# A change to a kernel

A Trainium2 kernel in raw Bass. Each change is traced through the code before it is run; then its result is given, and at the end why.

## The inputs

From the reference program:

~~~python
D_MODEL = 1024
BATCH = 1
SEQ = 256
DEPTH = 2
HEAD_DIM = 64
SB_HEADS = (3 * D_MODEL) // (8 * HEAD_DIM)
FOX_HEADS = (3 * D_MODEL) // (8 * HEAD_DIM)
SB_DIM = SB_HEADS * HEAD_DIM
FOX_DIM = FOX_HEADS * HEAD_DIM
POOL_WINDOWS = (2, 4, 8, 16)
POOL_DIM = D_MODEL // 4
POOL_GROUP = POOL_DIM // len(POOL_WINDOWS)
MIX_DIM = SB_DIM + FOX_DIM + POOL_DIM
SPLIT_POINTS = [SB_DIM, 2 * SB_DIM, 3 * SB_DIM,
                3 * SB_DIM + FOX_DIM, 3 * SB_DIM + 2 * FOX_DIM, 3 * SB_DIM + 3 * FOX_DIM,
                3 * SB_DIM + 3 * FOX_DIM + FOX_HEADS]
C_IN = 3 * SB_DIM + 3 * FOX_DIM + FOX_HEADS + POOL_DIM
Q_BLOCK = 128
MEM_LEN = 256
XA_HEADS = 4
XA_HEAD_DIM = D_MODEL // XA_HEADS
D_FF = ((8 * D_MODEL // 3 + 255) // 256) * 256
N_EXPERTS = 8
TOP_K = 2
MOE_BLOCK = 256
N_DENSE = (DEPTH + 1) // 2
N_MOE = DEPTH // 2
EPS = 1e-6
kernel_name = 'hymba_sb_fox_pool_moe_trunk'
_drawn_inputs = setup_inputs
def setup_inputs(seed: int = 0) -> dict:
    key = jax.random.key(seed)
    ks = jax.random.split(key, 26)
    f32 = jnp.float32
    def nrm(k, shape, fan_in):
        return jax.random.normal(k, shape, f32) * (fan_in ** -0.5)
    def gain(k, shape):
        return 1.0 + 0.05 * jax.random.normal(k, shape, f32)
    return {
        'x': jax.random.normal(ks[0], (BATCH, SEQ, D_MODEL), f32),
        'mem': jax.random.normal(ks[1], (BATCH, MEM_LEN, D_MODEL), f32),
        'mix_norm_pre': gain(ks[2], (DEPTH, D_MODEL)),
        'mix_norm_post': gain(ks[3], (DEPTH, D_MODEL)),
        'w_in': nrm(ks[4], (DEPTH, D_MODEL, C_IN), D_MODEL),
        'b_forget': 2.0 + 0.5 * jax.random.normal(ks[5], (DEPTH, FOX_HEADS), f32),
        'pool_w': nrm(ks[6], (DEPTH, len(POOL_WINDOWS), POOL_GROUP, POOL_GROUP), POOL_GROUP),
        'pool_scale': 1.0 + 0.1 * jax.random.normal(ks[7], (DEPTH, POOL_DIM), f32),
        'w_out': nrm(ks[8], (DEPTH, MIX_DIM, D_MODEL), MIX_DIM),
        'xa_norm_pre': gain(ks[9], (DEPTH, D_MODEL)),
        'xa_norm_post': gain(ks[10], (DEPTH, D_MODEL)),
        'mem_norm': gain(ks[11], (DEPTH, D_MODEL)),
        'xa_wq': nrm(ks[12], (DEPTH, D_MODEL, D_MODEL), D_MODEL),
        'xa_wkv': nrm(ks[13], (DEPTH, D_MODEL, 2 * D_MODEL), D_MODEL),
        'xa_wo': nrm(ks[14], (DEPTH, D_MODEL, D_MODEL), D_MODEL),
        'ffn_norm_pre': gain(ks[15], (DEPTH, D_MODEL)),
        'ffn_norm_post': gain(ks[16], (DEPTH, D_MODEL)),
        'dense_w_gate': nrm(ks[17], (N_DENSE, D_MODEL, D_FF), D_MODEL),
        'dense_w_up': nrm(ks[18], (N_DENSE, D_MODEL, D_FF), D_MODEL),
        'dense_w_down': nrm(ks[19], (N_DENSE, D_FF, D_MODEL), D_FF),
        'router_w': nrm(ks[20], (N_MOE, D_MODEL, N_EXPERTS), D_MODEL),
        'moe_w_gate': nrm(ks[21], (N_MOE, N_EXPERTS, D_MODEL, D_FF), D_MODEL),
        'moe_w_up': nrm(ks[22], (N_MOE, N_EXPERTS, D_MODEL, D_FF), D_MODEL),
        'moe_w_down': nrm(ks[23], (N_MOE, N_EXPERTS, D_FF, D_MODEL), D_FF),
    }
def setup_inputs(seed=0):
    import zlib
    import numpy as np
    out = dict(_drawn_inputs(seed))
    spreads = {}
    factors = {}
    for name, (base, spread) in spreads.items():
        noise = np.random.default_rng([zlib.crc32(name.encode()), seed]).standard_normal(out[name].shape)
        drawn = base * np.exp(spread * noise) if base else spread * noise
        out[name] = __import__('jax').numpy.asarray(drawn.astype(out[name].dtype))
    for name, factor in factors.items():
        out[name] = (out[name] * factor).astype(out[name].dtype)
    return out
~~~

## The kernel

This version passes the check below. Parts that the changes do not touch are left out, as marked.

~~~python
from contextlib import ExitStack, nullcontext
import numpy as np
import concourse.bass as bass
from concourse import mybir
ALU = mybir.AluOpType
ACT = mybir.ActivationFunctionType
AX_X = mybir.AxisListType.X
F32 = mybir.dt.float32
F32R = mybir.dt.float32r
I32 = mybir.dt.int32
U32 = mybir.dt.uint32
P = 128
D = 1024
SEQ = 256
DEPTH = 2
KT = D // P
TT = SEQ // P
HD = 64
HEADS = 6
MIX = HEADS * HD
# ... lines 21 to 24 left out
FFC = 256
STEPS = FF // FFC
FPS = FFC // P
EXPERTS = 8
WINDOWS = (2, 4, 8, 16)
PAD = WINDOWS[-1]
SMALL_DMAS = 2 + DEPTH * len(WINDOWS)
HALF = 512
BANKS = 8
LOW = -1.0e30
# ... lines 35 to 40 stand in the diff
PIECES = 30
MIXER = 3 * STEPS
HALF_BLOCK = P // 2
WIDE = 2 * FFC
# ... lines 45 to 66 left out
def splits(layer, name):
    return name in SPLIT_STAGES and (layer, name) != (DEPTH - 1, "ffT")
def movers():
    who = [0]
    for layer in range(DEPTH):
        who += [1 if splits(layer, name) or name in NORMED else (i + 1) % 2 for name, i in ORDER]
# ... lines 73 to 81 stand in the diff
TOTAL = C_MOE + MIXER * EXPERTS
def of_step(s):
# ... lines 84 to 90 left out
def lay_out(given):
    pieces = np.zeros((TOTAL, P, PIECE), np.float32)
# ... lines 93 to 95 left out
    for layer in range(DEPTH):
# ... lines 97 to 100 left out
        sb, forgetting = w_in[:, 2 * MIX:3 * MIX], w_in[:, 5 * MIX:6 * MIX]
# ... lines 102 to 105 left out
        at = slice(n * FFC, (n + 1) * FFC)
# ... lines 107 to 145 left out
def build(nc, a, out, consts_dram):
    with ExitStack() as ctx:
        def sb(name, shape, dt=F32):
            return ctx.enter_context(nc.sbuf_tensor(name, shape, dt))
        def sem(name):
            return ctx.enter_context(nc.semaphore(name))
        banks = ctx.enter_context(nc.psum_tensor("banks", [P, BANKS, HALF], F32))
        raw = sb("raw", [P, RAW, PIECE])
        w_high = sb("w_high", [P, SPLIT, PIECE], F32R)
        w_low = sb("w_low", [P, SPLIT, PIECE], F32R)
# ... lines 156 to 162 stand in the diff
        gcols = sb("gcols", [P, G_ROWS])
        stats = sb("stats", [P, 3, 2 * NORMS * DEPTH])
# ... lines 165 to 190 stand in the diff
        def low_rows(half, columns):
            return (eT, eT_low)[half][:, 0:columns // P, P:2 * P]
        def in_blocks(t):
            return t.rearrange("p (g n) -> p g n", n=P)
        def view(t, at, *dims):
            n = int(np.prod(dims))
            flat = t[:, at:at + n]
            if len(dims) == 1:
                return flat
            if len(dims) == 2:
                return flat.rearrange("p (a b) -> p a b", a=dims[0])
            return flat.rearrange("p (a b c) -> p a b c", a=dims[0], b=dims[1])
# ... lines 203 to 230 left out
        gpost = phase[:, 8192:9216]
# ... lines 232 to 267 left out
        consts_in = sem("consts_in")
# ... lines 269 to 274 left out
        gpost_in = sem("gpost_in")
        raw_in = [sem(f"raw_in{s}") for s in range(RAW)]
        high_ready = sem("high_ready")
        low_ready = sem("low_ready")
# ... lines 279 to 288 left out
        gained = sem("gained")
# ... lines 290 to 293 left out
        h_ready = sem("h_ready")
# ... lines 295 to 300 left out
        sb_scored, sb_soft, sb_kept, sb_summed, sb_logw, sb_wt, sb_out, sb_high, sb_mix = (
            sem(f"sb_{n}") for n in ("scored", "soft", "kept", "summed", "logw", "wt", "out", "high", "mix"))
# ... lines 303 to 324 left out
        def tile(layer, stage, i=0):
# ... lines 326 to 340 left out
        def wait_used(eng, layer, c, r):
# ... lines 342 to 350 left out
            if p >= PIECES or not isinstance(r, int) or r:
                eng.wait_ge(mixed, r * RAW + (c - SPLIT - before_mixer(layer) + 1))
        def weights(at, *dims):
            return view(w_high[:, at, :], 0, *dims), view(w_low[:, at, :], 0, *dims)
# ... lines 355 to 358 left out
        def split_tile(layer, stage, i):
            src = banks[:, tile(layer, stage, i) % BANKS, :]
# ... lines 361 to 364 left out
            for j in range(2):
                d = 2 * i + j
                g = GAIN_OF[stage] + KT * layer + d
                high, low = (mix_high, mix_low) if stage == "xaT" else (x_high, x_low)
                parts.append((high[:, d, :], src[:, j * SEQ:(j + 1) * SEQ], gcols[:, g:g + 1], low[:, d, :]))
            return parts
        def plain_tile(move, layer, stage, i):
            src = banks[:, tile(layer, stage, i) % BANKS, 0:SEQ]
# ... lines 373 to 393 left out
        c_moe = C_MOE
        def width(s):
            return of_step(s) * FFC
        def wait_mixed(eng, c):
            eng.wait_ge(mixed, MIXER + (c - c_moe + 1))
# ... lines 399 to 450 left out
        def blocks_of(s):
            return width(s) // P
        def bank_wide(half, s, j):
            return 4 + j + (half * blocks_of(s) if s == WIDE_STEPS - 1 else 0)
        def taken_at(e, half, s, j):
# ... lines 456 to 462 stand in the diff
        def decay_rows(h, at):
            first_row = HD - HD * (h % 2) + at
            return slice(first_row, first_row + HEADS)
# ... lines 466 to 469 left out
        def halves_of_output(dst, blocks):
# ... lines 471 to 476 stand in the diff
        @block.sync
        def _(sp):
            for t in range(TT):
                sp.dma_start(h_res[:, t, :], a["x"][0, t * P:(t + 1) * P, :]).then_inc(x_in[t], 16)
            sp.dma_start(cst[:, 0:C_FIRST], consts_dram[:, 0:C_FIRST]).then_inc(ident_in, 16)
            def load_gpost(layer, q):
                if q == 0:
                    sp.wait_ge(sb_mix, PAIRS * (layer + 1))
                    sp.wait_ge(fox_mix, PAIRS * (layer + 1))
                else:
                    sp.wait_ge(h_ready, TT * (3 * layer + q))
                name = ("mix_norm_post", "xa_norm_post", "ffn_norm_post")[q]
                sp.dma_start(gpost, a[name][layer:layer + 1, :].to_broadcast([P, D])).then_inc(gpost_in, 16)
            def load(c, r=0, n=None):
                if c >= RAW:
                    sp.wait_ge(low_ready, r * RAW + (c - RAW + 1))
                src = a["pieces"][bass.ds(n + c, 1), :, :].rearrange("o p n -> p (o n)") if n is not None else a["pieces"][c]
                sp.dma_start(raw[:, c % RAW, :], src).then_inc(raw_in[c % RAW], 16)
            def mixer(c):
                load(c)
                load(c + 1)
                with sp.Fori(0, (STEPS - 1) // 2) as n:
                    for j in range(6):
                        load(c + 2 + j, n, n * 6)
                load(c + MIXER - 1)
# ... lines 502 to 508 stand in the diff
                    if p == 26:
# ... lines 510 to 512 left out
                if layer == 0:
                    mixer(c)
                else:
                    for c in range(C_MOE, TOTAL):
                        load(c)
                load_gpost(layer, 2)
            sp.wait_ge(out_done, TT * 16)
        @block.gpsimd
        def _(pool):
            steps = [0]
# ... lines 523 to 526 left out
            pool.dma_start(w_forget[:, :, :, :], a["forget"]).then_inc(forget_in, 16)
            pool.dma_start(bias_f[0:HEADS, :], a["bias"]).then_inc(small_in, 16)
            pool.dma_start(router[:, :, :], a["router"]).then_inc(small_in, 16)
            chain(pool.memset(poolw[:, :, :, :], 0.0))
            for layer in range(DEPTH):
                for g in range(len(WINDOWS)):
                    r0 = 64 * (g % 2)
# ... lines 534 to 540 stand in the diff
                    for t in (fox_q, fox_k):
                        chain(pool.memset(t[own_rows(1 - odd), odd:HEADS:2, :], 0.0))
                for h in range(HEADS):
                    at = decay_rows(h, 32)
                    chain(pool.tensor_scalar(fox_q[at, h, :], ones[at, :], ident[at, at.start + h:at.start + h + 1], None,
                                             ALU.mult))
# ... lines 547 to 569 left out
            pool.wait_ge(xa_mix, XH * DEPTH)
            pool.dma_start(gpre, a["ffn_norm_pre"][last:last + 1, :].to_broadcast([P, D])).then_inc(gpre_in, 16)
# ... lines 572 to 582 left out
            def places(e):
                pool.wait_ge(gathered, KT * e)
                for t in range(TT):
                    pool.tensor_scalar(place[:, t, :], iota, rank[:, t, e:e + 1], chosen[:, t, e:e + 1],
                                       ALU.is_equal, ALU.mult).then_inc(place_ready, 1)
# ... lines 588 to 593 left out
        def _(act):
# ... lines 595 to 599 left out
            def move(out_, in_, scale=1.0):
                return act.activation(out_, in_, ACT.Copy, scale=scale)
# ... lines 602 to 608 stand in the diff
                act.activation(stats[:, 2, at], stats[:, 1, at], ACT.Exp, scale=-0.5).then_inc(rms_ready, 1)
            def rms(n, t, src):
                sums = stats[:, 0, 2 * n + t:2 * n + t + 1]
                chain(act.activation(xn[:, t, :], src[:, t, :], ACT.Square, accum_out=sums))
# ... lines 613 to 615 left out
            def rms_part(n, t, block, blocks, src):
                width = D // blocks
                sums = part_sums[:, t, block:block + 1]
                act.activation(xn[:, t, block * width:(block + 1) * width], src, ACT.Square,
# ... lines 620 to 676 left out
            def heads(layer):
                for i in range(1, HEADS + 2):
                    if 2 <= i < HEADS:
                        head_front(layer, i)
                    if i <= HEADS:
# ... lines 682 to 685 left out
                        move(fox_pT[:, j % 2, :], head_bank(layer, 5)[:, 0:TRI]).then_inc(fox_pt, 1)
# ... lines 687 to 715 left out
            def take_hidden(c, r, n, first=False):
                act.wait_ge(hidden_ready, n + 1)
                if not first:
                    act.wait_ge(mixed, r * RAW + (c + 3 - before_mixer(0)))
                move(hT_high, hidden).then_inc(hT_half, 1)
            def silu(c, r, n, blocks):
                act.wait_ge(mixed, r * RAW + (c + 1 - before_mixer(0)))
# ... lines 723 to 752 left out
            def take_gathered(e, tokens, columns, at):
                def some(groups):
                    for d in columns:
                        act.wait_ge(gathered, KT * e + d + 1)
                        dst = rows[:, e % 2, d * 2 * SEQ:(d + 1) * 2 * SEQ]
                        dst = dst.rearrange("p (s h) -> p h s" if groups == 1 else "p (h s) -> p h s", h=2)
                        src = banks[:, at(d), :].rearrange("p (h s) -> p h s", h=2)
                        some_slots = slice(0, groups * HALF_BLOCK)
                        move(dst[:, :, some_slots], src[:, :, some_slots]).then_inc(x_ready, 1)
                with act.If(tokens < HALF_BLOCK + 1):
                    some(1)
# ... lines 764 to 774 stand in the diff
                def take_silu(s):
                    act.wait_ge(block_taken, taken_at(e, 0, s, blocks_of(s) - 1))
                    whole = silu_wide[:, 0:blocks_of(s), slots]
                    act.activation(whole, whole, ACT.Silu).then_inc(silu_ready, 1)
                def take_hidden(s):
# ... lines 780 to 782 left out
                    parts = slice(0, blocks_of(s))
# ... lines 784 to 803 left out
            def expert(e, groups):
# ... lines 805 to 808 left out
                def low_half(kind, half, s):
                    if stacked:
                        wait_mixed(act, piece(e, kind, s, of_step(s) - 1))
                        move(low_rows(half, width(s)),
                             in_blocks(banks[:, bank_of(half, s, blocks - 1, blocks), 0:width(s)])).then_inc(rows_out, 1)
# ... lines 814 to 821 left out
                def take_turned(s):
                    act.wait_ge(hidden_turned, step_at(e, s) + 1)
                    src = turned_of(s, blocks)
                    move(eT_high[:, 0:2 * of_step(s), 0:blocks * P], src).then_inc(hT_half, 1)
# ... lines 826 to 834 left out
                for s in range(WIDE_STEPS):
# ... lines 836 to 849 left out
                    early = blocks == 2 or not two
# ... lines 851 to 873 left out
            for layer in range(DEPTH):
# ... lines 875 to 884 left out
                move(f_high, w_forget[:, layer, :, :]).then_inc(forget_high, 1)
# ... lines 886 to 929 left out
                else:
# ... lines 931 to 935 left out
                    split_behind(layer, "xo")
# ... lines 937 to 942 stand in the diff
                    for t in range(TT):
                        act.wait_ge(sum_added, 4 * (EXPERTS - 1) + 2 * (t + 1))
                        rms(norm(layer, 5), t, res)
            for t in range(TT):
                act.wait_ge(h_ready, TT * (3 * DEPTH - 1) + t + 1)
# ... lines 948 to 952 left out
        def _(dve):
# ... lines 954 to 961 left out
            def normed(n, t, dst, src):
                return dve.tensor_scalar(dst[:, t, :], src[:, t, :], inv_rms(n, t), None, ALU.mult)
            def pre(layer, q):
                for t in range(TT):
                    normed(norm(layer, 2 * q), t, xn, h_res).then_inc(xn_ready, 1)
            def give_gain(dst, src, at):
                return dve.tensor_tensor(dst, src, gpost[:, at], ALU.mult)
            def add_to_rows(t, rows, inv):
                dve.scalar_tensor_tensor(out=h_res[:, t, :], in0=rows, scalar=inv, in1=h_res[:, t, :], op0=ALU.mult,
                                         op1=ALU.add).then_inc(h_ready, 1)
            def move(out_, in_, scale=1.0):
                return dve.tensor_scalar(out_, in_, scale, None, ALU.mult)
            def low(out_, in_, high, gain=None):
                if gain is None:
                    return dve.tensor_tensor(out_, in_, plain(high), ALU.subtract)
                return dve.scalar_tensor_tensor(out=out_, in0=in_, scalar=gain, in1=plain(high), op0=ALU.mult,
# ... lines 978 to 984 stand in the diff
                    dve.wait_ge(tile_high, highs_before(n) + 1)
                    for high, src, gain, dst in split_tile(layer, stage, i):
                        ins = low(dst, src, high, gain)
                    ins.then_inc(tile_dve, 1)
                elif stage in NORMED:
                    q, t, at = NORMED.index(stage), i % 2, slice(i // 2 * FFC, (i // 2 + 1) * FFC)
                    if i == 0:
                        dve.wait_ge(gpost_in, 16 * (3 * layer + q + 1))
                    dve.wait_ge(part_squared, parts_before(layer, stage) + i + 1)
                    give_gain(res[:, t, at], banks[:, n % BANKS, 0:FFC], at).then_inc(tile_dve, 1)
# ... lines 995 to 1028 left out
            def head_front(layer, i):
# ... lines 1030 to 1037 left out
                dve.tensor_scalar(fox_nmax[:, i % 2, :], fox_max[:, i % 2, :], -1.0, None,
                                  ALU.mult).then_inc(fox_masked, 1)
# ... lines 1040 to 1042 left out
                dve.tensor_tensor(sb_keep[:, i % 2, :], sb_keep[:, i % 2, :], strict, ALU.mult).then_inc(sb_kept, 1)
# ... lines 1044 to 1049 left out
            def heads(layer):
                for i in range(1, HEADS + 2):
# ... lines 1052 to 1060 left out
                    if i >= 2 and i % 2 == 1:
                        pair = (i - 3) // 2
                        dve.wait_ge(sb_high, PAIRS * layer + pair + 1)
                        low(mix_low[:, pair, :], head_bank(layer, 7)[:, 0:SEQ], mix_high[:, pair, :]).then_inc(sb_mix, 1)
# ... lines 1065 to 1067 left out
            def cross_front(layer, i):
# ... lines 1069 to 1072 left out
                dve.tensor_scalar(x_nmax[:, i % 2, :], x_max[:, i % 2, :], -1.0, None, ALU.mult).then_inc(xa_max, 1)
# ... lines 1074 to 1089 left out
            def product(c, r, n, blocks):
                dve.wait_ge(silu_ready, n + 1)
                dve.wait_ge(mixed, r * RAW + (c + 2 - before_mixer(0)))
# ... lines 1093 to 1095 left out
                dve.tensor_tensor(hidden.rearrange("p b f -> p (b f)")[:, cols],
                                  silu_g.rearrange("p b f -> p (b f)")[:, cols],
                                  banks[:, 5, cols], ALU.mult).then_inc(hidden_ready, 1)
            def take_hidden(n):
                dve.wait_ge(hT_half, n + 1)
                low(hT_low, hidden, hT_high).then_inc(hT_ready, 1)
# ... lines 1102 to 1110 left out
            def take_output(layer, c):
                dve.wait_ge(gpost_in, 16 * (3 * layer + 3))
                before = parts_before(layer, "y")
                for t in range(TT):
# ... lines 1115 to 1118 left out
                    for hh in (1, 0):
# ... lines 1120 to 1122 left out
                        give_gain(res[:, t, at], banks[:, 2 * t + hh, :], at).then_inc(y_taken, 1)
                    dve.wait_ge(y_taken, 2 * t + 2)
                    add_to_rows(t, res[:, t, :], inv_rms(norm(layer, 5), t))
            def find_places(e):
                for t in range(TT):
                    dve.tensor_scalar(place[:, t, :], iota, rank[:, t, e:e + 1], chosen[:, t, e:e + 1],
                                      ALU.is_equal, ALU.mult).then_inc(place_ready, 1)
            def dense(layer, c):
# ... lines 1131 to 1133 left out
                    for j in range(2):
                        step(layer, c + 5 + 3 * j, k, k * 2 + (2 + j), 2)
# ... lines 1136 to 1145 stand in the diff
                dst = res[:, t, hh * HALF:(hh + 1) * HALF]
                if e == 0:
                    move(dst, banks[:, i, :]).then_inc(sum_added, 1)
                else:
                    dve.tensor_tensor(dst, banks[:, i, :], dst, ALU.add).then_inc(sum_added, 1)
            def wide_expert(e, groups):
                n = WIDE_SLOTS[groups]
                slots = slice(0, n)
# ... lines 1154 to 1162 left out
                def multiply(s):
# ... lines 1164 to 1166 left out
                    dve.tensor_tensor(whole, whole, sums_up[:, 0:blocks_of(s), slots], ALU.mult).then_inc(hidden_ready, 1)
                def take_hidden(s):
                    dve.wait_ge(hT_half, step_at(e, s) + 1)
                    parts = slice(0, blocks_of(s))
                    if groups == 4:
                        low(eT_low[:, parts, slots], silu_wide[:, parts, slots], eT_high[:, parts, slots]).then_inc(hT_ready, 1)
                        return
                    first, rest = slice(0, P), slice(P, n)
                    low(eT_low[:, parts, first], silu_wide[:, parts, first], eT_high[:, parts, first])
                    low(eT_high[:, parts, P + HALF_BLOCK:n + HALF_BLOCK], silu_wide[:, parts, rest],
                        eT_high[:, parts, rest]).then_inc(hT_ready, 1)
                for s in range(WIDE_STEPS):
                    dve.wait_ge(hT_ready, step_at(e, s))
                    sums("gate", 0, s, silu_wide)
# ... lines 1181 to 1195 stand in the diff
                    if s:
                        ahead(piece(e, "down", s - 1, 1))
                wait_mixed(dve, piece(e, "down", WIDE_STEPS - 1))
                move(*halves_of_output(y_sb, 2)[1]).then_inc(y_dve, 1)
                ahead(piece(e, "down", WIDE_STEPS - 1))
            def expert(e, groups):
# ... lines 1202 to 1204 left out
                def multiply(s):
# ... lines 1206 to 1211 left out
                    dve.tensor_tensor(both, both, banks[:, at:at + blocks, 0:width(s)], ALU.mult).then_inc(hidden_ready, 1)
                def take_turned(s):
                    dve.wait_ge(hT_half, step_at(e, s) + 1)
                    src, parts = turned_of(s, blocks), slice(0, 2 * of_step(s))
# ... lines 1216 to 1258 left out
            def route_rows():
                chain(move(fold[:, :], fold_plain))
                dve.wait_ge(gpre_in, 16)
                dve.wait_ge(tile_full, after(DEPTH - 1, "ffT"))
                for t in range(TT):
                    dve.tensor_tensor(xn[:, t, :], xn[:, t, :], gpre, ALU.mult).then_inc(row_gained, 1)
                for t in range(TT):
                    dve.wait_ge(row_high, t + 1)
                    low(xn_low[:, t, :], xn[:, t, :], xn_high[:, t, :]).then_inc(row_low, 1)
# ... lines 1268 to 1309 left out
            def take_gathered(tokens, columns):
                def some(groups):
                    for d in columns:
# ... lines 1313 to 1315 left out
                        src = banks[:, d, :].rearrange("p (h s) -> p h s", h=2)
                        some_slots = slice(0, groups * HALF_BLOCK)
                        move(dst[:, :, some_slots], src[:, :, some_slots]).then_inc(x_ready, 1)
# ... lines 1319 to 1322 left out
            for layer in range(DEPTH):
# ... lines 1324 to 1328 left out
                if layer:
                    split(layer - 1, first_piece(layer) - 1 + SPLIT)
                dve.wait_ge(forget_high, layer + 1)
                low(f_low, w_forget[:, layer, :, :], f_high).then_inc(forget_low, 1)
                if layer == 0:
# ... lines 1334 to 1340 stand in the diff
                decay(layer)
                if layer == 0:
                    for k in range(KT):
                        g = G_FF + KT * (DEPTH - 1) + k
                        ins = dve.tensor_scalar(router[:, k, :], router[:, k, :], gcols[:, g:g + 1], None, ALU.mult)
# ... lines 1346 to 1377 left out
                else:
                    route_rows()
                    route()
# ... lines 1381 to 1386 stand in the diff
                    gained_rows = (inner.rearrange("p a b -> p (a b)"), y_sb[:, 0, :])
                    for t in range(TT):
                        for hh in range(2):
                            add_share(EXPERTS - 1, 2 * t + hh)
                        dve.wait_ge(sum_added, 4 * (EXPERTS - 1) + 2 * (t + 1))
                        give_gain(gained_rows[t], res[:, t, :], slice(0, D)).then_inc(gained, 1)
                    for t in range(TT):
                        inv = inv_rms(norm(layer, 5), t)
                        dve.wait_ge(gained, t + 1)
                        add_to_rows(t, gained_rows[t], inv)
            dve.br("dve_done").branch_hint(leave)
            other_classes(dve, "dve", expert)
        @block.tensor
        def _(pe):
# ... lines 1401 to 1431 left out
            def pieces(layer, stage, tokens=None, x=x_parts, turned=None, of=None):
                for i in range(COUNT[stage]) if of is None else of:
# ... lines 1434 to 1438 left out
                    if i % 2 == 0:
                        c = first_piece(layer) + PIECE_TILES.index((stage, i))
                        pe.wait_ge(high_ready, c + 1)
                        pe.wait_ge(low_ready, c + 1)
                        wt = weights(c % SPLIT, KT, FFC)
# ... lines 1444 to 1546 left out
            def wait_parts(c):
                pe.wait_ge(high_ready, c + 1)
                pe.wait_ge(low_ready, c + 1)
            def gate_or_up(c, at, half, turned=None, before=None):
# ... lines 1551 to 1553 left out
                wt = weights(at, KT, FFC)
# ... lines 1555 to 1561 left out
            def down(c, at, n, begin=False, halves=False):
                wait_parts(c)
                pe.wait_ge(hT_ready, n + 1)
                wt = weights(at, FPS, D)
# ... lines 1566 to 1587 left out
            def share(e, halves):
                pe.wait_ge(spread_ready, e + 1)
                pe.wait_ge(y_act, e + 1)
                pe.wait_ge(y_dve, e + 1)
                def add(blocks):
                    for i in halves:
                        t, hh = i // 2, i % 2
                        for m in range(blocks):
                            ins = pe.matmul(banks[:, i, :], spread[:, m, t * P:(t + 1) * P],
                                            y_sb[:, m, hh * HALF:(hh + 1) * HALF], start=(m == 0), stop=(m == blocks - 1))
                        ins.then_inc(sum_full, 1)
                with pe.If(counts["pe"][e] < P + 1):
                    add(1)
                with pe.Else():
                    add(2)
            def expert(e, groups):
                blocks = (groups + 1) // 2
                each = rows[:, e % 2, :].rearrange("p (k n) -> p k n", k=KT)
                planes = rows[:, e % 2, :].rearrange("p (k h s) -> p k h s", k=KT, h=2)
# ... lines 1607 to 1612 left out
                def columns(kind, half, s):
                    per = KT // of_step(s)
# ... lines 1615 to 1621 stand in the diff
                                              parts(wt, every, k, every), i == 0 and k == 0,
                                              i == of_step(s) - 1 and k == per - 1, stacked(b))
                        ins.then_inc(mixed, 1)
                def whole(half, s):
# ... lines 1626 to 1629 left out
                    pe.matmul(in_blocks(banks[:, bank_of(half, s, blocks - 1, blocks), 0:width(s)]), fold[:, :],
                              low_rows(half, width(s)), start=False, stop=True, skip_group_check=True).then_inc(done, 1)
# ... lines 1632 to 1639 left out
                def outputs(s, of=None, parts_of=None):
                    of = range(blocks) if of is None else of
                    pe.wait_ge(hT_ready, step_at(e, s) + 1)
                    if e and s == 0:
                        pe.wait_ge(sum_added, 4 * e)
# ... lines 1645 to 1651 stand in the diff
                                for j in range(FPS):
                                    ins = product(banks[:, 2 * b + hh, :],
                                                  (eT_high[:, 2 * i + j, cols], eT_low[:, 2 * i + j, cols]),
                                                  parts(wt, every, j, slice(hh * HALF, (hh + 1) * HALF)),
# ... lines 1656 to 1665 left out
                def next_rows(pair, at):
                    if e + 1 < EXPERTS:
                        if blocks == 1 and pair[0]:
                            pe.wait_ge(x_ready, KT * (e + 1) + pair[0])
                        gather(e + 1, pair, at)
                def wide_columns(kind, half, s):
                    n = WIDE_SLOTS[groups]
                    per = KT // of_step(s)
# ... lines 1674 to 1680 stand in the diff
                                    pe.wait_ge(block_taken, taken_at(e, 0, s, j))
                                elif s:
                                    pe.wait_ge(block_taken, taken_at(e, 1, s - 1, j + 2 * half))
                                if e + 1 < EXPERTS and s > 1 and bank_wide(half, s, j) == 6:
                                    pe.wait_ge(x_ready, KT * (e + 1) + 2 * (s - 1))
                            dst, cols = banks[:, bank_wide(half, s, j), :], slice(j * P, (j + 1) * P)
                            for k in range(per):
                                x = planes[:, i * per + k, :, :]
                                pe.matmul(dst[:, 0:2 * n].rearrange("p (h s) -> p h s", h=2), w_h[:, k, cols], x[:, :, 0:n],
                                          start=(i == 0 and k == 0), stop=False, skip_group_check=True)
                                ins = pe.matmul(dst[:, 0:SEQ], w_l[:, k, cols], x[:, 0, :], start=False,
                                                stop=(i == of_step(s) - 1 and k == per - 1), skip_group_check=True)
# ... lines 1693 to 1695 left out
                def wide_expert():
# ... lines 1697 to 1699 left out
                    for s in range(WIDE_STEPS):
                        if s == 4:
# ... lines 1702 to 1711 stand in the diff
                            pe.wait_ge(block_taken, taken_at(e, 1, s, blocks_of(s) - 1))
                            gather(e + 1, (2 * s - 2, 2 * s - 1), lambda d: 6 + d % 2)
# ... lines 1714 to 1717 left out
                    return ahead
                pe.wait_ge(x_ready, KT * (e + 1))
# ... lines 1720 to 1722 left out
                for s in range(WIDE_STEPS):
                    if s == 3:
                        ahead = pe.mark_branch_hint_location()
# ... lines 1726 to 1760 left out
                    if 1 <= s <= 4 and e + 1 < EXPERTS:
                        pe.wait_ge(x_ready, KT * (e + 1) + 2 * s)
# ... lines 1763 to 1769 left out
            for layer in range(DEPTH):
# ... lines 1771 to 1774 left out
                for k in range(KT):
                    ins = product(dst[0:HEADS, 0:SEQ], parts((f_high, f_low), every, k, every), parts(x_parts, every, k, every),
                                  k == 0, k == KT - 1)
                ins.then_inc(tile_full, 1)
                pieces(layer, "fqk")
                pieces(layer, "sqk")
# ... lines 1781 to 1787 stand in the diff
                pieces(layer, "v", x_parts, of=range(4))
                wait_moved(pe, tile(layer, "v", 2))
# ... lines 1790 to 1826 left out
                ahead, every_row = strict[:, 0:P], ones[:, 0:P]
# ... lines 1828 to 1861 left out
~~~

## The check

Each version is built for the chip and then run in the instruction-level simulator with its race detector on. The run must end, and the outputs must be finite and agree with the reference within bounds. A version can fail by a data race, a semaphore race, a deadlock, NaN or inf, wrong values, a read of memory that it has not written, or a refusal by the build. The simulator fills memory that was never written with NaN and refuses most reads of bytes that still belong to an earlier tile. The race detector takes semaphore waits and drains, with what follows from them, as order. Queue order serves between TensorE's matmuls and transposes, except in the row-tile case below; on another engine it does not order a compute instruction's write after an earlier compute instruction's read, whatever the distance. It also counts as data races, when nothing orders them, two engines on one PSUM bank and 32-partition quadrant, reads included; two matmuls from different row tiles of one tiling mode into one bank and quadrant; and two Pool instructions in which different Q7 cores both read or both write the same 16 partitions, the cores being counted from each operand's start partition. A wait on an engine's compute instruction covers its earlier compute instructions. Most reads of SBUF or PSUM bytes last written under another tensor's name are refused, padding included.

## Change 1, to the kernel above

~~~diff
--- before.py
+++ after.py
@@ -35,6 +35,7 @@
 TRI = P + SEQ
 RAW = 6
 SPLIT = 3
+AHEAD = SPLIT + 1
 PIECE = KT * FFC
 PIECE_DMAS = 1
 NORMS = 7
@@ -73,9 +74,10 @@
     return who
 MOVER = movers()
 C_IDENT, C_EPS, C_FIRST = 0, 128, 132
-C_TRI, C_NEG, C_ONES = 132, 260, 388
-C_STRICT, C_MIN, C_CAUSAL = 644, 1028, 1412
-C_IOTA, C_INV, C_TWICE, C_FOLD, C_END = 1796, 2052, 2564, 2692, 2820
+C_IOTA, C_TWICE, C_FOLD, C_KEPT = 132, 388, 516, 644
+C_TRI, C_NEG, C_ONES = 644, 772, 900
+C_STRICT, C_MIN, C_CAUSAL = 1156, 1540, 1924
+C_INV, C_END = 2308, 2820
 G_MIX, G_XA, G_MEM, G_FF, G_POOL, G_ROWS = 0, 16, 32, 48, 64, 68
 GAIN_OF = {"mixT": G_MIX, "xaT": G_XA, "memT": G_MEM, "ffT": G_FF}
 C_MOE = (DEPTH - 1) * (PIECES + MIXER) + PIECES
@@ -156,7 +158,7 @@
         h_res = sb("h_res", [P, TT, D])
         rows = sb("rows", [P, 2, 2 * KT * SEQ], F32R)
         res = sb("res", [P, TT, D])
-        cst = sb("cst", [P, C_END])
+        cst = sb("cst", [P, C_KEPT])
         eT = sb("eT", [P, GROUPS, SEQ], F32R)
         hT_high, hT_low = eT[:, 0:FPS, :], eT[:, FPS:2 * FPS, :]
         f_high, f_low = (eT[:, i, 0:KT * HEADS].rearrange("p (k h) -> p k h", k=KT) for i in range(2))
@@ -165,26 +167,29 @@
         small = sb("small", [P, 328])
         count_i = sb("count_i", [P, EXPERTS], I32)
         topi = sb("topi", [P, TT, 8], U32)
-        poolw = sb("poolw", [P, DEPTH, 2, P])
-        w_forget = sb("w_forget", [P, DEPTH, KT, HEADS])
         with ExitStack() as before_experts:
             xn = before_experts.enter_context(nc.sbuf_tensor("xn", [P, TT, D], F32))
             phase = before_experts.enter_context(nc.sbuf_tensor("phase", [P, 9 * D], F32))
+            early = before_experts.enter_context(nc.sbuf_tensor("early", [P, C_END - C_KEPT], F32))
+            poolw = before_experts.enter_context(nc.sbuf_tensor("poolw", [P, DEPTH, 2, P], F32))
+            w_forget = before_experts.enter_context(nc.sbuf_tensor("w_forget", [P, DEPTH, KT, HEADS], F32))
         xn_low = sb("xn_low", [P, TT, D], F32R)
         xn_high = sb("xn_high", [P, TT, D], F32R)
         place = sb("place", [P, TT, SEQ], F32R)
         eT_low = sb("eT_low", [P, GROUPS, SEQ], F32R)
         after_heads = sb("after_heads", [P, 4096])
         fold = sb("fold", [P, P], F32R)
+        high_more = sb("high_more", [P, PIECE], F32R)
+        low_more = sb("low_more", [P, PIECE], F32R)
         ident = cst[:, C_IDENT:C_IDENT + P]
-        neg_tri = cst[:, C_TRI:C_TRI + P]
-        neg_ones = cst[:, C_NEG:C_NEG + P]
-        ones = cst[:, C_ONES:C_ONES + SEQ]
-        strict = cst[:, C_STRICT:C_STRICT + TRI]
-        low_min = cst[:, C_MIN:C_MIN + TRI]
-        causal = cst[:, C_CAUSAL:C_CAUSAL + TRI]
+        neg_tri = early[:, C_TRI - C_KEPT:C_TRI + P - C_KEPT]
+        neg_ones = early[:, C_NEG - C_KEPT:C_NEG + P - C_KEPT]
+        ones = early[:, C_ONES - C_KEPT:C_ONES + SEQ - C_KEPT]
+        strict = early[:, C_STRICT - C_KEPT:C_STRICT + TRI - C_KEPT]
+        low_min = early[:, C_MIN - C_KEPT:C_MIN + TRI - C_KEPT]
+        causal = early[:, C_CAUSAL - C_KEPT:C_CAUSAL + TRI - C_KEPT]
         iota = cst[:, C_IOTA:C_IOTA + SEQ]
-        inv_count = cst[:, C_INV:C_INV + 2 * SEQ].rearrange("p (c t) -> p c t", c=2)
+        inv_count = early[:, C_INV - C_KEPT:C_INV + 2 * SEQ - C_KEPT].rearrange("p (c t) -> p c t", c=2)
         twice = cst[:, C_TWICE:C_TWICE + P]
         fold_plain = cst[:, C_FOLD:C_FOLD + P]
         eps = cst[:, C_EPS:C_EPS + 1]
@@ -456,7 +461,7 @@
             return TAKEN * e + 2 * WIDE // P * s + half * blocks_of(s) + j + 1
         def filled_at(e, half, s, j):
             return FILLED * e + 2 * (WIDE // P - 1) * s + half * (blocks_of(s) - 1) + j + 1
-        sums_up = view(cst, C_STRICT, WIDE // P, SEQ)
+        sums_up = view(after_heads, D, WIDE // P, SEQ)
         silu_wide = view(after_heads, 2048, WIDE // P, SEQ)
         def own_rows(h):
             return slice(HD * (h % 2), HD * (h % 2) + HD)
@@ -471,6 +476,15 @@
             if blocks == 1:
                 return [(dst[:, 0, j * HALF:(j + 1) * HALF], banks[:, j, :]) for j in range(2)]
             return [(dst[:, j, :], banks[:, 2 * j:2 * j + 2, :].rearrange("p a b -> p (a b)")) for j in range(2)]
+        more_split = c_moe + SPLIT
+        def split_slot(c):
+            return c % SPLIT if c < more_split else (SPLIT, *((more_split + i) % SPLIT for i in range(SPLIT)))[(c - more_split) % AHEAD]
+        def high_at(c):
+            return w_high[:, split_slot(c), :] if split_slot(c) < SPLIT else high_more[:, :]
+        def low_at(c):
+            return w_low[:, split_slot(c), :] if split_slot(c) < SPLIT else low_more[:, :]
+        def weights_of(c, *dims):
+            return view(high_at(c), 0, *dims), view(low_at(c), 0, *dims)
         counts = {}
         chosen_in = {name: [] for name in ("act", "dve", "pe")}
         block = ctx.enter_context(nc.Block())
@@ -502,7 +516,8 @@
             for layer in range(DEPTH):
                 for p in range(PIECES):
                     if (layer, p) == (0, SPLIT):
-                        sp.dma_start(cst[:, C_FIRST:C_END], consts_dram[:, C_FIRST:C_END]).then_inc(consts_in, 16)
+                        sp.dma_start(cst[:, C_FIRST:C_KEPT], consts_dram[:, C_FIRST:C_KEPT]).then_inc(consts_in, 16)
+                        sp.dma_start(early[:, :], consts_dram[:, C_KEPT:C_END]).then_inc(consts_in, 16)
                     if p == 14:
                         load_gpost(layer, 0)
                         sp.dma_start(mem_n[:, :, :], a["mem"][0].rearrange("(t p) d -> p t d", p=P)).then_inc(mem_in, 16)
@@ -534,7 +549,7 @@
                     pool.dma_start(poolw[r0:r0 + 64, layer, g // 2, r0:r0 + 64],
                                    a["pool_w"][layer, g]).then_inc(small_in, 16)
             pool.wait_ge(ident_in, 16)
-            pool.wait_ge(consts_in, 16)
+            pool.wait_ge(consts_in, 2 * 16)
             for layer in range(DEPTH):
                 wait_moved(pool, after(layer, "mixT"))
                 for odd in range(2):
@@ -602,7 +617,7 @@
             def split(layer, c, r=0):
                 wait_used(act, layer, c, r)
                 act.wait_ge(raw_in[c % RAW], (r + c // RAW + 1) * (16 * PIECE_DMAS))
-                move(w_high[:, c % SPLIT, :], raw[:, c % RAW, :]).then_inc(high_ready, 1)
+                move(high_at(c), raw[:, c % RAW, :]).then_inc(high_ready, 1)
             def inverse_rms(n, t, sums, bias):
                 at = slice(2 * n + t, 2 * n + t + 1)
                 chain(act.activation(stats[:, 1, at], sums, ACT.Ln, bias=bias, scale=1.0 / D))
@@ -764,11 +779,12 @@
                 with act.Else():
                     some(GROUPS)
             def ahead(c):
-                c += SPLIT
+                c += AHEAD
                 if c < c_moe + MIXER * EXPERTS:
-                    wait_mixed(act, c - SPLIT)
+                    if c > more_split:
+                        wait_mixed(act, c - AHEAD)
                     act.wait_ge(raw_in[c % RAW], (c // RAW + 1) * (16 * PIECE_DMAS))
-                    move(w_high[:, c % SPLIT, :], raw[:, c % RAW, :]).then_inc(high_ready, 1)
+                    move(high_at(c), raw[:, c % RAW, :]).then_inc(high_ready, 1)
             def wide_expert(e, groups):
                 slots = slice(0, WIDE_SLOTS[groups])
                 following = counts["act"][e + 1] if e + 1 < EXPERTS else None
@@ -937,6 +953,7 @@
                     act.wait_ge(rank_ready, 1)
                     counts["act"] = [count_of(act, 0)]
                     take_gathered(0, counts["act"][0], (0, 1, 2, 4, 6), lambda d: d)
+                    ahead(c_moe - 1)
                     experts(act, "act", expert)
                     act.preload_act_table_set("natural_log_exp_and_others")
                     leave = act.mark_branch_hint_location()
@@ -978,7 +995,7 @@
                                                 op1=ALU.subtract)
             def split(layer, c, r=0):
                 dve.wait_ge(high_ready, r * RAW + (c + 1))
-                low(w_low[:, c % SPLIT, :], raw[:, c % RAW, :], w_high[:, c % SPLIT, :]).then_inc(low_ready, 1)
+                low(low_at(c), raw[:, c % RAW, :], high_at(c)).then_inc(low_ready, 1)
             def take(layer, stage, i):
                 n = tile(layer, stage, i)
                 if splits(layer, stage):
@@ -1136,10 +1153,10 @@
                 step(layer, c + MIXER - 4, 0, STEPS - 1, 2)
                 take_output(layer, c + MIXER - 1)
             def ahead(c):
-                c += SPLIT
+                c += AHEAD
                 if c < c_moe + MIXER * EXPERTS:
                     dve.wait_ge(high_ready, c + 1)
-                    low(w_low[:, c % SPLIT, :], raw[:, c % RAW, :], w_high[:, c % SPLIT, :]).then_inc(low_ready, 1)
+                    low(low_at(c), raw[:, c % RAW, :], high_at(c)).then_inc(low_ready, 1)
             def add_share(e, i):
                 t, hh = i // 2, i % 2
                 dve.wait_ge(sum_full, e * 4 + (i + 1))
@@ -1181,15 +1198,12 @@
                     for i in range(of_step(s)):
                         ahead(piece(e, "gate", s, i))
                     if e and s == 0:
-                        add_share(e - 1, 0)
-                        add_share(e - 1, 1)
+                        for i in range(4):
+                            add_share(e - 1, i)
                     sums("up", 1, s, sums_up)
                     multiply(s)
                     for i in range(of_step(s)):
                         ahead(piece(e, "up", s, i))
-                    if e and s == 0:
-                        add_share(e - 1, 2)
-                        add_share(e - 1, 3)
                     if s:
                         ahead(piece(e, "down", s - 1, 0))
                     take_hidden(s)
@@ -1334,7 +1348,7 @@
                     for c in range(1, SPLIT):
                         split(0, c)
                     dve.wait_ge(ident_in, 16)
-                    dve.wait_ge(consts_in, 16)
+                    dve.wait_ge(consts_in, 2 * 16)
                 take_all(layer, "u")
                 take_all(layer, "f")
                 take_all(layer, "fqk")
@@ -1381,6 +1395,7 @@
                     split_behind(layer, "xo")
                     counts["dve"] = [count_of(dve, 0)]
                     take_gathered(counts["dve"][0], (3, 5, 7))
+                    ahead(c_moe - 1)
                     experts(dve, "dve", expert)
                     leave = dve.mark_branch_hint_location()
                     dve.wait_ge(gpost_in, 16 * 3 * DEPTH)
@@ -1615,7 +1630,7 @@
                     for i in range(of_step(s)):
                         c = piece(e, kind, s, i)
                         wait_parts(c)
-                        wt = weights(c % SPLIT, per, width(s))
+                        wt = weights_of(c, per, width(s))
                         for b in range(blocks):
                             for k in range(per):
                                 ins = product(banks[:, bank_of(half, s, b, blocks), 0:width(s)], rows_of(b, i * per + k),
@@ -1645,7 +1660,7 @@
                     for i in range(of_step(s)) if parts_of is None else parts_of:
                         c = piece(e, "down", s, i)
                         wait_parts(c)
-                        wt = weights(c % SPLIT, FPS, D)
+                        wt = weights_of(c, FPS, D)
                         for b in of:
                             cols = slice(b * P, (b + 1) * P)
                             for hh in range(2):
@@ -1674,7 +1689,7 @@
                     for i in range(of_step(s)):
                         c = piece(e, kind, s, i)
                         wait_parts(c)
-                        w_h, w_l = weights(c % SPLIT, per, width(s))
+                        w_h, w_l = weights_of(c, per, width(s))
                         for j in range(blocks_of(s)):
                             if i == 0:
                                 if half and of_step(s) == 2:
@@ -1702,10 +1717,8 @@
                             ahead = pe.mark_branch_hint_location()
                         wide_columns("gate", 0, s)
                         if e and s == 0:
-                            share(e - 1, (0, 1))
+                            share(e - 1, range(4))
                         wide_columns("up", 1, s)
-                        if e and s == 0:
-                            share(e - 1, (2, 3))
                         if s:
                             outputs(s - 1)
                         if e + 1 < EXPERTS and 1 <= s <= 4:
@@ -1781,7 +1794,7 @@
                 pe.wait_ge(pool_ready, layer + 1)
                 if layer == 0:
                     pe.wait_ge(small_in, SMALL_DMAS * 16)
-                    pe.wait_ge(consts_in, 16)
+                    pe.wait_ge(consts_in, 2 * 16)
                 for c in range(COUNT["pool"]):
                     pe.matmul(bank(tile(layer, "pool", c))[:, 0:SEQ], poolw[:, layer, c, :], pool_r[:, c, :],
                               start=True, stop=True).then_inc(tile_full, 1)
~~~

### Trace

1. Hunks in order.
- `AHEAD = SPLIT + 1` is a new constant.
- Constants are re-laid: `C_KEPT` = 644, `C_END` = 2820.
- `cst` shrinks from 2820 to 644 words.
- `early`, `poolw` and `w_forget` enter `before_experts`; `high_more` and `low_more` are allocated after it; views are rebased.
- `sums_up` moves from `cst` to `after_heads` at word 1024.
- `split_slot`, `high_at`, `low_at` and `weights_of` are added.
- Constant loading becomes two DMAs on `consts_in`; Pool, DVE and PE wait for 32.
- ACT and DVE `split` and `ahead` use the helpers, `ahead` with distance 4; each gets `ahead(c_moe - 1)`.
- DVE `add_share` and PE `share` in `wide_expert`: all four halves now come between gate and up.
- PE weights in the experts use `weights_of`.

2. Constants. The kept part is ident 0..127, eps 128, iota 132..387, twice 388..515, fold 516..643. Early begins with tri at 644, neg 772, ones 900, strict 1156 (384 words), min 1540, causal 1924, inv 2308..2819. Each view subtracts `C_KEPT`. The two DMAs cover 132:644 and 644:2820 with no hole. Two DMAs share `consts_in`, and the Trainium skill's DMA page warns that an intermediate value says nothing of which bytes landed. The three printed waits ask for `2 * 16`, the whole sum of both, so this closes.

3. Slot map. FF is ((2730 + 255)//256)*256 = 2816, so STEPS = 11, MIXER = 33, C_MOE = 63 + 30 = 93, TOTAL = 93 + 264 = 357 and `more_split` = 96. Pieces 93, 94, 95 use slots 0, 1, 2. Then 96 → 3, 97 → 0, 98 → 1, 99 → 2, 100 → 3. Each piece reuses the slot of c-4. The last, 356, has (356 - 96) % 4 = 0, slot 3.

4. Does the ring wait for its reader? `ahead(93)` makes c = 97 and `wait_mixed(act, c - AHEAD)` waits for piece 93, the former owner of slot 0. `ahead(92)` makes c = 96 without a mixed wait, into slot 3, which no earlier piece used. Its raw wait is on `raw_in[0]` for (16 + 1)*16; pieces 0, 6, ..., 96 are 17 loads. Load 102 waits for `low_ready` 97, given by the split of 96, issued before any expert. No cycle appears, and DVE reads the high part after `high_ready` c + 1.

5. Shares. In `wide_expert`, for e ≥ 1, PE issues gate of step 0, `share(e - 1, range(4))`, then up. DVE there takes gate, four shares, then up. `add_share` waits for `sum_full` e*4 + i + 1 in increasing order. DVE therefore reaches the sums of up after all four share matmuls have ended. Which bytes of `after_heads` words 1024..2047 have another owner, such as `y_sb`, stands in lines left out. Printed lines give `silu_wide` at 2048..3071, which is disjoint. This stays open without a finding.

6. Memory under `before_experts`, in bytes per partition from its start:
- xn 0..8192
- phase 8192..45056
- early 45056..53760
- poolw 53760..55808
- w_forget 55808..56192

The stack closes and the later tensors take the same space: xn_low 0..8192, xn_high 8192..16384, place 16384..18432. `eT_low` has GROUPS = 4 (four 64-row groups of 256, and `hT_low` ends at 2*FPS = 4), 18432..22528. after_heads is 22528..38912, fold 38912..39424. Now high_more (2048 words) is 39424..47616 and low_more 47616..55808. The peak moves from 45056 to 56192, +11136 bytes, while `cst` gives back 8704 and poolw with w_forget 2432, also 11136. Space is unchanged, so no build refusal follows.

7. Which old names under the two new tensors are still live? `early` holds ones and strict at 46080..48640, read by PE for routing (`ahead, every_row = strict[:, 0:P], ones[:, 0:P]`). ACT first writes high_more after `act.wait_ge(rank_ready, 1)` and after gathering, and DVE follows on `high_ready`. The producer of `rank_ready` is unseen, but the ranks depend on those matmuls. Nothing shows a fault there. The poolw bytes are read in the pool stage, long before.

8. `gpost = phase[:, 8192:9216]` starts at 8192 + 32768 = 40960 and ends at 45056. In the old layout fold ended at 39424, below gpost. Now high_more, 39424..47616, covers all of it: words 384..1407 of high_more are gpost. When is gpost written last? SP at layer 1 runs `for c in range(C_MOE, TOTAL): load(c)` and then `load_gpost(layer, 2)`, which waits for `h_ready` 2*(3 + 2) = 10, met before the experts. The only later order comes from load 356: `low_ready` ≥ 356 - 6 + 1 = 351, so pieces through 350 have been split.

9. Does that order the gpost DMA against slot 3? Its owners near the end are 348, 352 and 356. A split of 350 implies mixed through 346 (`wait_mixed(act, c - AHEAD)`). PE's reads of 348 from high_more are implied only by the split of 352, which 351 does not demand. ACT's writes of 352 and 356 into high_more, DVE's reads of them for low_more and PE's reads lie later still. None waits for `gpost_in`; the printed wait is `dve.wait_ge(gpost_in, 16 * 3 * DEPTH)` after `experts(...)`. The DMA write of 40960..45056 is therefore unordered with PE reads of 348, with ACT writes of 352 and 356, and with reads of both.

10. Could some schedule hide this? SP cannot issue the DMA after the last use, since no SP wait refers to `mixed` or to `low_ready` above 351. If it lands before ACT writes 356, DVE's final `give_gain(gained_rows[t], res[:, t, :], slice(0, D))` reads weights as gains. If it lands later, PE multiplies by gains. Both also touch the refusal of bytes written under another name, but the missing order exists on every schedule.

11. Remaining places. `sums` through `halves_of_output` keep their DVE and ACT operands in SBUF or PSUM with legal types; `weights_of` gives F32R views of the same size as before. PE's `wait_parts(c)` still asks for c + 1 on both ready semaphores, and pieces are produced in increasing order from 96. No other fault appears in printed lines.

12. Weighing. The ring of four and the constants split hold. The faulty place is high_more lying over the live gpost, where a DMA write meets ACT writes and PE reads with no wait between. A foreign-name read or wrong gains would be consequences met at or after that race. The forecast is a data race in SBUF during the last expert.

Verdict before the run: it fails with a data race (chance of passing: 5 in 100).

### Result

The version failed with a data race.

~~~text
RaceCondition: Single-core race (core 0)
WRITE(phase) without proper synchronization with prior op READ(high_more) which is PE instruction #8609, but this WRITE is only synchronized with PE instructions through #8596. The current op is SDMA packets on HWDGE queue of SP (qSPDynamicHW) engines 0,1,2,3,4,5,6,7,8,9,10,11,12,13,14,15 (#369 on engine 0).
Prior Instruction I-23274 :  PE Matmult wait:S[low_ready]>=349 out=[dt.float32@banks_set+2560:[[4096, 128], [1, 512]]] in=[dt.float32r@high_more_set:[[2048, 128], [1, 512]], dt.float32r@rows_set+4096:[[8192, 128], [1, 128]]] start_tensor_calc=True stop_tensor_calc=False tile_size=(128, 128) tile_position=(0, 0) 
Current Instruction I-787 :  SP DMACopy wait:S[h_ready]>=10 out=[dt.float32@phase_set+8192:[[9216, 128], [1, 1024]]] in=[dt.float32@in_ffn_norm_post_dram_set+1024:[[0, 128], [1, 1024]]] queue=qSPDynamicHW mode=Copy oob_is_err=True cce_op=AluOpType.bypass single_packet=False ant_dge_precooked=True  update:S[gpost_in]+=16
~~~

## Trying a fix

Steps 8 and 9 found it. The current write to `phase_set+8192` is `gpost`, waiting only for `h_ready` 10; PE #8609, with `low_ready` 349, reads piece 348 in `high_more`. PE is covered through #8596. The load must wait until piece 356 is mixed.

~~~diff
--- before.py
+++ after.py
@@ -531,4 +531,5 @@
                     for c in range(C_MOE, TOTAL):
                         load(c)
+                    wait_mixed(sp, TOTAL - 1)
                 load_gpost(layer, 2)
             sp.wait_ge(out_done, TT * 16)
~~~

`wait_mixed(sp, TOTAL - 1)` asks for 33 + 264 = 297, the last piece's increment. PE's `wait_parts` bring ACT's writes and DVE's reads of `high_more` before it, so the load follows every use. No expert waits for `gpost_in`, so no cycle appears, and space is unchanged. The risk is a left-out `mixed` increment that differs between expert classes, or a fault after the point where the run stopped; both look unlikely. Chance of passing: 87 in 100.

The patched version passed the check.

The run confirms that the patch cures the fault: the check passed, though the patched version was not run on a chip. The wait for count 297 is placed exactly after PE's last read of 356. It gives up the overlap of the last gains load with the final expert. "The load must wait until piece 356 is mixed" is too strong: a place outside `high_more` for the gains would also serve. That `mixed` reaches 297 in each expert class was taken from left-out lines.

## Why change 1 failed

A scope's closing frees its bytes for later tensors but orders nothing: a late write through an old view must be ordered with the new tensor's writes and reads. That follows from the code's reuse of the space of `before_experts`. Before the change `gpost` lay beyond `fold`, the last tensor there, so `h_ready` was enough.

A chip could be harmed (not run): an early DMA loses its gains to pieces 352 and 356, and one landing amid PE's reads corrupts weights. The Trainium skill's DMA page says that DMA engines do not wait on semaphores: any such wait happens on the issuing sequencer before dispatch.

The trace in hindsight. The forecast was right, and steps 8 and 9 decided it.

Step 10 is false twice. "SP cannot issue the DMA after the last use": 351 is a lower bound, so a delayed SP could; nothing guarantees it. "If it lands later, PE multiplies by gains": a DMA landing after PE's last read of 356 leaves both products and gains right.

Step 6's `GROUPS` = 4 rested on a left-out line. Step 5 left the owner of `after_heads` words 1024..2047 open, and step 7 the producer of `rank_ready`. The fix changes neither, and the patched version passes, so the simulator finds no fault there.

To carry over. When a change enlarges tensors that reuse a closed scope's space, place every old view in bytes against the new tensors and find its last read and write, late DMAs included. Then check that waits order these with both the writers and the readers of the new tensor, not only with the splits that fill it.
